# A change to a kernel

A Trainium2 kernel in Tile. Each change is traced through the code before it is run; then its result is given, and at the end why.

## The inputs

From the reference program:

~~~python
D_MODEL = 1024
BATCH = 1
SEQ = 256
DEPTH = 2
HEAD_DIM = 64
N_HEADS_DIL = D_MODEL // 128
N_HEADS_FOX = D_MODEL // 128
BRANCH_W = N_HEADS_DIL * HEAD_DIM
D_SSM = BRANCH_W
SSM_GROUP = 16
N_SSM_GROUPS = D_SSM // SSM_GROUP
SSM_STATE = 64
DT_MIN = 1e-3
DT_MAX = 1e-1
DIL_PATTERNS = ((128, 1), (512, 4), (2048, 16))
ROPE_THETA = 500000.0
ROPE_DIM = HEAD_DIM // 4
Q_BLOCK = 128
N_MEM = 256
N_HEADS_X = 4
HEAD_DIM_X = D_MODEL // N_HEADS_X
D_FF = 2816
N_EXPERTS = 8
TOP_K = 2
D_FF_EXPERT = 1408
N_DENSE = (DEPTH + 1) // 2
N_MOE = DEPTH // 2
N_BRANCH = 3
DEEPNORM_ALPHA = (2 * DEPTH) ** 0.25
DEEPNORM_BETA = (8 * DEPTH) ** -0.25
LN_EPS = 1e-5
IN_SPLITS = (D_SSM, 3 * BRANCH_W, 3 * BRANCH_W, N_HEADS_FOX, N_BRANCH * D_MODEL)
N_IN = sum(IN_SPLITS)
kernel_name = "hybrid_s5_dilated_fox_moe_deepnorm"
F32 = jnp.float32
~~~

The reference program's inputs, by name, type and shape:

~~~text
x: float32 [1, 256, 1024]
mem: float32 [1, 256, 1024]
positions: int32 [1, 256]
w_in: float32 [2, 1024, 6664]
b_forget: float32 [2, 8]
ssm_lambda_re: float32 [2, 32, 64]
ssm_lambda_im: float32 [2, 32, 64]
ssm_log_dt: float32 [2, 32]
ssm_b_re: float32 [2, 32, 64, 16]
ssm_b_im: float32 [2, 32, 64, 16]
ssm_c_re: float32 [2, 32, 16, 64]
ssm_c_im: float32 [2, 32, 16, 64]
ssm_d: float32 [2, 512]
w_glu: float32 [2, 512, 512]
w_branch: float32 [2, 3, 512, 1024]
w_mix_out: float32 [2, 1024, 1024]
ln_mix_g: float32 [2, 1024]
ln_mix_b: float32 [2, 1024]
w_xq: float32 [2, 1024, 1024]
w_xk: float32 [2, 1024, 1024]
w_xv: float32 [2, 1024, 1024]
w_xo: float32 [2, 1024, 1024]
ln_x_g: float32 [2, 1024]
ln_x_b: float32 [2, 1024]
ffn_w_gate: float32 [1, 1024, 2816]
ffn_w_up: float32 [1, 1024, 2816]
ffn_w_down: float32 [1, 2816, 1024]
moe_w_router: float32 [1, 1024, 8]
moe_b_router: float32 [1, 8]
moe_w_gate: float32 [1, 8, 1024, 1408]
moe_w_up: float32 [1, 8, 1024, 1408]
moe_w_down: float32 [1, 8, 1408, 1024]
ln_ffn_g: float32 [2, 1024]
ln_ffn_b: float32 [2, 1024]
~~~

## The kernel

This version passes the check below. Parts that the changes do not touch are left out, as marked.

~~~python
import math
import concourse.bass as bass
import concourse.tile as tile
from concourse import mybir
from concourse.masks import make_identity
F32 = mybir.dt.float32
F32R = mybir.dt.float32r
I32 = mybir.dt.int32
U32 = mybir.dt.uint32
AF = mybir.ActivationFunctionType
ALU = mybir.AluOpType
AX = mybir.AxisListType
PSUM = bass.MemoryType.PSUM
P = 128
D = 1024
KT = 8
S = 256
NT = 2
# ... lines 19 to 22 left out
NPIECE = 16
# ... lines 24 to 43 left out
class Trunk:
# ... lines 45 to 62 left out
    def after(self, units, fn):
        self.later.append([units, fn])
# ... lines 65 to 76 left out
        for _ in gen:
            pass
    def run(self):
# ... lines 80 to 84 left out
            tc.tile_pool(name="slot", bufs=18) as self.slots,
            tc.tile_pool(name="mm", bufs=3, space=PSUM) as self.mm,
            tc.tile_pool(name="aux", bufs=5, space=PSUM) as self.aux,
        ):
            self.make_plan()
            self.ident = self.const.tile([P, P], F32, name="ident")
# ... lines 91 to 102 left out
    def slot(self, shape, dt=F32, name="slot"):
        return self.slots.tile(shape, dt, name=name, tag="slot")
    def bank(self, pool, name="bank"):
        return pool.tile([P, 512], F32, name=name, tag=pool.name)
    def work(self, shape, name, dt=F32):
        return self.small.tile(shape, dt, name=name, tag="work", bufs=8)
    def sm(self, shape, name, dt=F32, bufs=2):
        return self.small.tile(shape, dt, name=name, tag=name, bufs=bufs)
    def make_plan(self):
        a = self.a
        def ws(w, k, c0, c1):
# ... lines 114 to 128 left out
        for l in range(DEPTH):
# ... lines 130 to 132 left out
            ws(w, 8, OFF_U, OFF_U + BW)
            if l == 0:
                ws(a["w_xk"][0], 8, 0, D)
            ws(w, 8, OFF_FOX, OFF_FOX + 2 * BW)
            xs(w, OFF_DIL, OFF_DIL + 3 * BW)
            for n in (2, 1):
                ws(w, 8, OFF_G + n * D, OFF_G + (n + 1) * D)
                ws(wb[n], 4, 0, D)
            ws(w, 8, OFF_G, OFF_G + BW)
            ws(a["w_glu"][l], 4, 0, BW)
            ws(w, 8, OFF_G + BW, OFF_G + D)
            ws(wb[0], 4, 0, D)
            down(a["w_mix_out"][l], KT)
            xs(a["w_xv"][l], 0, 512)
            ws(a["w_xq"][l], 8, 0, D)
            xs(a["w_xv"][l], 512, D)
            down(a["w_xo"][l], KT)
            if l == 0:
                ws(a["w_xk"][1], 8, 0, D)
            if l % 2 == 0:
                for c in range(0, DFF, 256):
                    ws(a["ffn_w_gate"][l // 2], 8, c, c + 256)
                    ws(a["ffn_w_up"][l // 2], 8, c, c + 256)
# ... lines 156 to 162 left out
    def load_raw(self, item):
        src, k, n = item
        t = self.slot([P, k, n], name="raw")
        self.nc.sync.dma_start(t, src)
        return t
    def prefetch(self, end):
        while self.issued < min(len(self.plan), end):
# ... lines 170 to 175 left out
    def split(self, raw, keep=False):
        k, n = raw.shape[1], raw.shape[2]
        if keep:
            t = self.slot([P, 2, k, n], F32R, name="split")
        else:
            t = self.splits.tile([P, 2, k, n], F32R, name="split", tag="split")
        self.nc.scalar.copy(t[:, 0], raw)
        self.nc.vector.tensor_sub(t[:, 1], raw, t[:, 0].bitcast(F32))
        return t[:, 0], t[:, 1]
    def parts(self, dst, ps, scale=1.0):
        self.nc.scalar.mul(dst[0], ps, scale)
        hi = dst[0].bitcast(F32)
        if scale == 1.0:
            self.nc.vector.tensor_sub(dst[1], ps, hi)
        else:
            self.nc.vector.scalar_tensor_tensor(dst[1], ps, scale, hi, op0=ALU.mult, op1=ALU.subtract)
    def mm3(self, ps, left, right, first, last):
        (lh, ll), (rh, rl) = left, right
        mm = self.nc.tensor.matmul
        mm(ps, lh, rh, start=first, stop=False)
        mm(ps, lh, rl, start=False, stop=False)
        mm(ps, ll, rh, start=False, stop=last)
    def gemm_ws(self, chunks, k, mov, evac):
        w = 1024 // k
        pair = 0
        for _ in range(chunks):
            raw = self.next_raw()
            n = raw.shape[2]
            ps = None
            for c in range(0, n, w):
                wh, wl = self.split(raw[:, :, c:c + w])
                for j in range(0, w, P):
                    f = (c + j) // P
                    if f % 2 == 0:
                        ps = self.bank(self.mm).rearrange("p (a b) -> p a b", a=2)
# ... lines 211 to 217 left out
    def gemm_xs(self, groups, stat, evac, mid=None):
        for g in range(groups):
            ps, held = None, []
            for half in range(2):
                raw = self.next_raw()
                n = raw.shape[2]
                if ps is None:
                    ps = [self.bank(self.mm)[:, :n] for _ in range(NT)]
                def one(t, k, parts):
                    for j in range(2):
                        s = slice(t * P, t * P + P)
                        self.mm3(ps[t], (stat[0][:, k + j, s], stat[1][:, k + j, s]),
                                 (parts[0][:, j], parts[1][:, j]), k + j == 0, k + j == KT - 1)
                for c in range(0, 4, 2):
                    parts = self.split(raw[:, c:c + 2])
                    k = half * 4 + c
                    if mid:
                        held.append((k, parts))
# ... lines 236 to 247 left out
    def banks4(self, name):
        b = [self.bank(self.mm, name) for _ in range(3)] + [self.bank(self.aux, name)]
        return [b[0:2], b[2:4]]
    def gemm_down(self, k, stat, last=3):
        ps = self.banks4("down")
        def one(t, n, kk, parts):
            s = slice(n * 512, n * 512 + 512)
            self.mm3(ps[t][n], stat(kk, t), (parts[0][:, 0, s], parts[1][:, 0, s]), kk == 0, kk == k - 1)
        tail = []
        for i in range(0, k, 2):
            raw = self.next_raw()
            for j in range(raw.shape[1]):
                parts = self.split(raw[:, j:j + 1], k - last <= i + j < k - 3)
                if i + j >= k - last:
                    tail.append((i + j, parts))
# ... lines 263 to 273 left out
    def make_constants(self):
# ... lines 275 to 279 left out
        df = self.slot([P, 4, 384], F32, name="distf")
        nc.vector.tensor_copy(df[:, 0], d)
        nc.vector.tensor_scalar(self.causal, df[:, 0], 0.0, NEG, op0=ALU.is_lt, op1=ALU.mult)
        self.tri = c.tile([P, S], F32, name="tri")
        nc.gpsimd.memset(self.tri, 1.0)
        nc.gpsimd.affine_select(self.tri, self.tri, pattern=[[1, S]], compare_op=ALU.is_ge, fill=0.0,
# ... lines 286 to 288 left out
        pf = c.tile([P, 2], F32, name="pf")
        nc.vector.tensor_copy(pf[:, 0:1], pi[:, 0:1])
        self.fsel = fs = c.tile([32, 5], F32, name="fsel")
        for b in range(1, 4):
            nc.vector.tensor_scalar(fs[:, b:b + 1], pf[:32, 0:1], 8.0 * b, None, op0=ALU.is_ge)
        nc.vector.tensor_scalar(fs[:, 0:1], fs[:, 1:2], -1.0, 1.0, op0=ALU.mult, op1=ALU.add)
        for b in range(1, 3):
            nc.vector.tensor_sub(fs[:, b:b + 1], fs[:, b:b + 1], fs[:, b + 1:b + 2])
        nc.vector.tensor_scalar_mul(fs[:, 4:5], fs[:, 0:1], -1.0)
        self.fwt = fw = c.tile([32, 6], F32, name="fwt")
        nc.vector.tensor_copy(fw[:, 0:2], fs[:, 2:4])
        nc.vector.tensor_add(fw[:, 2:3], fs[:, 0:1], fs[:, 1:2])
        nc.vector.tensor_scalar_mul(fw[:, 3:5], fs[:, 0:2], -1.0)
        nc.vector.tensor_add(fw[:, 5:6], fs[:, 2:3], fs[:, 3:4])
        fi = c.tile([32, 2, 8], I32, name="fi")
        nc.gpsimd.iota(fi[:, 0], pattern=[[-1, 8]], base=16, channel_multiplier=1)
        nc.vector.tensor_single_scalar(fi[:, 1], fi[:, 0], 7, op=ALU.bitwise_and)
        self.fmask = c.tile([32, 8], F32, name="fmask")
        nc.vector.tensor_copy(self.fmask, fi[:, 1])
        nc.vector.tensor_scalar(self.fmask, self.fmask, 0.0, None, op0=ALU.is_equal)
        self.neghalf = c.tile([P, 1], F32, name="neghalf")
        nc.gpsimd.memset(self.neghalf, -0.5)
        self.bforget = c.tile([P, DEPTH, NH], F32, name="bforget")
        src = self.a["b_forget"]
        nc.sync.dma_start(self.bforget, bass.AP(tensor=src.tensor, offset=src.offset,
                                                ap=[[0, P], [1, DEPTH * NH]]))
        yield
        nc.vector.tensor_single_scalar(pi[:, 1:2], pi[:, 0:1], 16, op=ALU.bitwise_and)
        nc.vector.tensor_copy(pf[:, 1:2], pi[:, 1:2])
        self.gmask = c.tile([P, 4], F32, name="gmask")
# ... lines 319 to 324 stand in the diff
            nc.vector.tensor_single_scalar(di, d, m, op=ALU.bitwise_and)
            nc.vector.tensor_copy(df[:, 2], di)
            nc.vector.scalar_tensor_tensor(df[:, 1], df[:, 2], 0.0, df[:, 1],
                                           op0=ALU.is_equal, op1=ALU.add)
        yield
        self.dilbias = c.tile([P, 384], F32, name="dilbias")
        nc.vector.tensor_scalar(df[:, 2], df[:, 1], 0.0, NEG, op0=ALU.is_equal, op1=ALU.mult)
        for m in (2.0, 3.0):
            nc.vector.tensor_scalar(df[:, 3], df[:, 1], m, math.log(m), op0=ALU.is_equal, op1=ALU.mult)
            nc.vector.tensor_add(df[:, 2], df[:, 2], df[:, 3])
        nc.vector.tensor_add(self.dilbias, df[:, 2], self.causal)
        self.rope_tables()
    def sincos(self, ang, sin, cosm1, w):
        nc = self.nc
        nc.vector.tensor_scalar(w, ang, 1.0 / (2 * math.pi), MAGIC, op0=ALU.mult, op1=ALU.add)
        nc.vector.tensor_scalar_add(w, w, -MAGIC)
        for part in (TWO_PI_HI, TWO_PI_MID, TWO_PI_LO):
            nc.vector.scalar_tensor_tensor(ang, w, -part, ang, op0=ALU.mult, op1=ALU.add)
        nc.vector.tensor_scalar(ang, ang, PI_SAFE, -PI_SAFE, op0=ALU.min, op1=ALU.max)
        nc.scalar.activation(sin, ang, AF.Sin)
        nc.scalar.activation(w, ang, AF.Sin, scale=0.5)
        nc.vector.scalar_tensor_tensor(cosm1, w, -2.0, w, op0=ALU.mult, op1=ALU.mult)
# ... lines 347 to 366 left out
    def to_features(self, src, t, dst):
        nc = self.nc
        for h in range(2):
            ps = self.bank(self.aux, "tp").rearrange("p (a b) -> p a b", a=4)
            for i in range(4):
                k = 4 * h + i
                nc.tensor.transpose(ps[:, i], src[:, k * P:(k + 1) * P], self.ident)
            self.parts([m[:, 4 * h:4 * h + 4, t * P:t * P + P] for m in dst], ps)
    def x_features(self, t):
        if t == 0:
            self.xt = self.new_features("xt")
        self.to_features(self.x[:, t], t, self.xt)
    def new_features(self, name):
        return (self.slot([P, KT, S], F32R, name=name + "h"), self.slot([P, KT, S], F32R, name=name + "l"))
    def load_x(self):
        self.x = self.slot([P, NT, D], name="x")
        src = self.a["x"].rearrange("o (t p) d -> p (o t) d", p=P)
        for t in range(NT):
            for h in range(2):
                s = slice(h * 512, h * 512 + 512)
                self.nc.sync.dma_start(self.x[:, t, s], src[:, t, s])
            self.prefetch(t + 1)
    def load_gb(self, g, b):
        gb = self.slot([P, 2, D], name="gb")
        for i, src in enumerate((g, b)):
            self.nc.sync.dma_start(gb[:, i], bass.AP(tensor=src.tensor, offset=src.offset,
                                                     ap=[[0, P], [1, D]]))
        return gb
    def residual(self, ps, t):
        for n in range(2):
            s = slice(n * 512, n * 512 + 512)
            self.nc.vector.scalar_tensor_tensor(self.x[:, t, s], self.x[:, t, s], ALPHA, ps[n],
                                                op0=ALU.mult, op1=ALU.add)
    def normalize(self, t, gb):
        nc = self.nc
        x = self.x[:, t]
        st = self.sm([P, 2, 6], "lnst")
        for n in range(2):
            nc.vector.bn_stats(st[:, n], x[:, n * 512:n * 512 + 512])
        mv = self.sm([P, 2], "lnmv")
        nc.vector.bn_aggr(mv, st.rearrange("p a b -> p (a b)"))
        rs = self.sm([P, 2], "lnrs")
        nc.vector.tensor_scalar_add(rs[:, 0:1], mv[:, 1:2], LN_EPS)
        nc.gpsimd.tensor_tensor(rs[:, 1:2], rs[:, 0:1], self.neghalf, op=ALU.pow)
        for n in range(2):
            s = slice(n * 512, n * 512 + 512)
            nc.vector.scalar_tensor_tensor(x[:, s], x[:, s], mv[:, 0:1], gb[:, 0, s],
                                           op0=ALU.subtract, op1=ALU.mult)
            nc.vector.scalar_tensor_tensor(x[:, s], x[:, s], rs[:, 1:2], gb[:, 1, s],
                                           op0=ALU.mult, op1=ALU.add)
    def add_norm(self, ps, gb, t):
        self.residual(ps[t], t)
        self.normalize(t, gb)
    def ssm_params(self):
        nc, c, a = self.nc, self.const, self.a
        n = DEPTH * NPIECE
        rows = self.work([n, 3, P], "lamrows")
        nc.sync.dma_start(rows[:, 0], a["ssm_lambda_re"].rearrange("l (i g) s -> (l i) (g s)", g=2))
        nc.sync.dma_start(rows[:, 1], a["ssm_lambda_im"].rearrange("l (i g) s -> (l i) (g s)", g=2))
        ldt = self.sm([n, 2], "ldt", bufs=1)
        nc.sync.dma_start(ldt, a["ssm_log_dt"].rearrange("l (i g) -> (l i) g", g=2))
        drow = self.work([DEPTH * 4, P], "drow")
        nc.sync.dma_start(drow, a["ssm_d"].rearrange("l (k p) -> (l k) p", p=P))
        nc.vector.tensor_copy(rows[:, 2].rearrange("p (g s) -> p g s", g=2),
                              ldt[:, :, None].to_broadcast([n, 2, 64]))
        yield
        ps = self.bank(self.aux, "lam")
        for j in range(3):
            nc.tensor.transpose(ps[:, j * n:(j + 1) * n], rows[:, j], self.ident[:n, :n])
        nc.tensor.transpose(ps[:, 3 * n:3 * n + 8], drow, self.ident[:8, :8])
        lam = self.work([P, 16, n], "lamw")
        nc.vector.tensor_copy(lam[:, 0:3].rearrange("p a b -> p (a b)"), ps[:, :3 * n])
# ... lines 439 to 466 stand in the diff
        nc.vector.reciprocal(den, den)
        yield
        self.quo = c.tile([P, 2, n], F32, name="quo")
        nc.vector.tensor_mul(t1, nr, lre)
        nc.vector.tensor_mul(t2, ni, lim)
        nc.vector.tensor_add(t1, t1, t2)
        nc.vector.tensor_mul(self.quo[:, 0], t1, den)
        nc.vector.tensor_mul(t1, ni, lre)
# ... lines 475 to 621 stand in the diff
        self.gelup = gp = self.slot([P, 2, 4, S], F32R, name="gelup")
        y = uy[:, 1]
        for k in range(0, 4, 2):
            ks = slice(k, k + 2)
            nc.vector.tensor_mul(w[:, 0, ks], y[:, ks], y[:, ks])
            nc.vector.tensor_scalar(w[:, 0, ks], w[:, 0, ks], 0.044715, 1.0, op0=ALU.mult, op1=ALU.add)
            nc.vector.tensor_mul(w[:, 0, ks], w[:, 0, ks], y[:, ks])
            nc.scalar.activation(w[:, 1, ks], w[:, 0, ks], AF.Tanh, scale=GELU_C)
            nc.vector.scalar_tensor_tensor(w[:, 0, ks], w[:, 1, ks], 1.0, y[:, ks], op0=ALU.add, op1=ALU.mult)
            nc.scalar.mul(gp[:, 0, ks], w[:, 0, ks], 0.5)
            nc.vector.scalar_tensor_tensor(gp[:, 1, ks], w[:, 0, ks], 0.5, gp[:, 0, ks].bitcast(F32),
                                           op0=ALU.mult, op1=ALU.subtract)
            yield
    def few_weights(self, src):
        nc = self.nc
        w = self.sm([P, KT, 8], "wfew", bufs=1)
        nc.sync.dma_start(w, src.rearrange("(k p) n -> p k n", p=P))
        wp = self.slot([P, 2, KT, 16, 8], F32R, name="wfewp")
        wide = w[:, :, None, :].to_broadcast([P, KT, 16, 8])
        nc.scalar.copy(wp[:, 0], wide)
        nc.vector.tensor_sub(wp[:, 1], wide, wp[:, 0].bitcast(F32))
        return wp.rearrange("p a k r n -> p a k (r n)")
    def few_outputs(self, wp, s):
        ps = self.bank(self.aux, "few")[:, :s.stop - s.start]
# ... lines 646 to 649 left out
        self.nc.scalar.copy(z, ps[:8])
        return z
    def forget_bias(self, l):
        nc = self.nc
        wp = self.few_weights(self.a["w_in"][l][:, OFF_F:OFF_F + NH])
        yield
        zt = self.few_outputs(wp, slice(0, S))
        yield
        ps = self.bank(self.aux, "flog")
        for t in range(NT):
            nc.tensor.transpose(ps[:, t * NH:(t + 1) * NH], zt[:, t * P:(t + 1) * P], self.ident[:8, :8])
        w = self.sm([P, 6, NT, NH], "fw", bufs=1)
        z, e, u, d, lg, m = (w[:, j] for j in range(6))
        nc.vector.tensor_add(z, ps[:, :NT * NH].rearrange("p (t h) -> p t h", t=NT),
                             self.bforget[:, l][:, None, :].to_broadcast([P, NT, NH]))
        nc.vector.scalar_tensor_tensor(e, z, -1.0, z, op0=ALU.mult, op1=ALU.min)
        nc.scalar.activation(e, e, AF.Exp)
# ... lines 667 to 675 left out
        lf = self.sm([P, NT, 4, NH], "lf", bufs=1)
        for j in range(4):
            nc.vector.scalar_tensor_tensor(lf[:, :, j], z, 0.0, lg, op0=ALU.min, op1=ALU.subtract)
        yield
        yield
        pc = self.bank(self.aux, "fcum")[:32, :S]
        nc.tensor.matmul(pc, lf[:, 0].rearrange("p j h -> p (j h)"), self.tri, start=True, stop=False)
        nc.tensor.matmul(pc[:, P:S], lf[:, 1].rearrange("p j h -> p (j h)"), self.tri[:, :P],
# ... lines 684 to 686 left out
        nc.scalar.copy(ch, pc)
        nc.vector.tensor_sub(cl, pc, ch.bitcast(F32))
        fq = self.sm([32, S], "fq", bufs=1)
        fk = self.sm([32, S], "fk", F32R, bufs=1)
        for i, dst in ((0, fq), (3, fk)):
            w = self.work([32, S], "fcw")
            nc.vector.tensor_scalar(w, ch.bitcast(F32), self.fwt[:, i:i + 1], self.fwt[:, i + 2:i + 3],
                                    op0=ALU.mult, op1=ALU.add)
            nc.vector.scalar_tensor_tensor(dst, cl, self.fwt[:, i + 1:i + 2], w, op0=ALU.mult, op1=ALU.add)
        self.forget = (fq, fk)
        yield
    def heads(self, qk, v, yt, bias, forget=False):
        nc = self.nc
        spans = ((0, slice(0, P)), (1, slice(P, 384)))
        st, py = {}, {}
        def weights(h):
            hp, j = h // 2, h % 2
            r = slice(64 * j, 64 * j + 64)
            q, k = qk[r, 0, hp], qk[r, 1, hp]
            ps = self.bank(self.aux, "sc")
            if forget:
                fq = self.work([32, S], "fqh", F32R)
                nc.gpsimd.tensor_scalar(fq, self.forget[0], self.fmask[:, h:h + 1], None, op0=ALU.mult)
            for t, cs in spans:
                ts = slice(t * P, t * P + P)
                nk = P * (t + 1)
                nc.tensor.matmul(ps[:, cs], q[:, ts], k[:, :nk], start=True, stop=not forget,
                                 tile_position=(r.start, 0))
                if forget:
                    nc.tensor.matmul(ps[:, cs], fq[:, ts], self.forget[1][:, :nk], start=False, stop=True)
            p = self.work([P, 512], "p")
            mx = self.sm([P, 6], "mx", bufs=4)
            for t, cs in spans:
                nc.vector.tensor_tensor_reduce(p[:, cs], ps[:, cs], bias[:, cs], -1.0, 3e38, op0=ALU.add,
                                               op1=ALU.min, accum_out=mx[:, t:t + 1])
            for t, cs in spans:
                nc.scalar.activation(p[:, cs], p[:, cs], AF.Exp, bias=mx[:, t:t + 1], scale=-1.0,
                                     accum_out=mx[:, 2 + t:3 + t])
            nc.vector.reciprocal(mx[:, 4:6], mx[:, 2:4])
            for t, cs in spans:
                nc.scalar.mul(p[:, cs], p[:, cs], mx[:, 4 + t:5 + t])
            return p
        def turn(p):
            pt = self.bank(self.aux, "pt")
            for c in range(3):
                nc.tensor.transpose(pt[:, c * P:(c + 1) * P], p[:, c * P:(c + 1) * P], self.ident)
            pts = self.work([P, 512], "pts")
            nc.scalar.copy(pts[:, :384], pt[:, :384])
            return pts
        def values(h, pts):
            hp, j = h // 2, h % 2
            r = slice(64 * j, 64 * j + 64)
            if j == 0:
                py[hp] = self.bank(self.aux, "py")
            o = py[hp]
            vs = slice(h * HD, (h + 1) * HD)
            nc.tensor.matmul(o[r, :S], v[:, 0, vs], pts[:, :S], start=True, stop=False,
                             tile_position=(0, r.start))
            nc.tensor.matmul(o[r, P:S], v[:, 1, vs], pts[:, S:384], start=False, stop=True,
                             tile_position=(0, r.start))
            if j == 1:
                nc.scalar.copy(yt[:, 0, hp], o[:, :S])
                nc.vector.tensor_sub(yt[:, 1, hp], o[:, :S], yt[:, 0, hp].bitcast(F32))
        for i in range(NH + 3):
# ... lines 751 to 756 left out
            yield
    def rope(self, dq, t):
        nc = self.nc
        v = dq[:, t].rearrange("p (h e) -> p h e", e=HD)
        x1, x2 = v[:, :, :8], v[:, :, 8:16]
        cc = self.rcos[:, t][:, None, :].to_broadcast([P, 16, 8])
        ss = self.rsin[:, t][:, None, :].to_broadcast([P, 16, 8])
        w = self.work([P, 4, 16, 8], "rope")
        nc.vector.tensor_mul(w[:, 0], x1, cc)
        nc.vector.tensor_mul(w[:, 1], x2, ss)
        nc.vector.tensor_mul(w[:, 2], x2, cc)
        nc.vector.tensor_mul(w[:, 3], x1, ss)
        nc.vector.tensor_sub(x1, w[:, 0], w[:, 1])
        nc.vector.tensor_add(x2, w[:, 2], w[:, 3])
    def dil_features(self, dq, dqk, j, h):
        nc = self.nc
        ps = self.bank(self.aux, "dqt").rearrange("p (a b) -> p a b", a=2)
        for i in range(2):
            c = j * BW + (2 * h + i) * P
            for t in range(NT):
                nc.tensor.transpose(ps[:, i, t * P:(t + 1) * P], dq[:, t, c:c + P], self.ident)
        if j == 0:
            nc.scalar.mul(dqk[:, 0, 2 * h:2 * h + 2], ps, HD ** -0.5)
        else:
            nc.scalar.copy(dqk[:, 1, 2 * h:2 * h + 2], ps)
    def branch(self, n, yt, gate):
        nc = self.nc
        def evac(pair, ps):
            fs = slice(2 * pair, 2 * pair + 2)
            if n == 2:
                nc.vector.scalar_tensor_tensor(self.merged[:, fs], gate[:, fs], 1.0, ps, op0=ALU.add, op1=ALU.mult)
                return
            w = self.work([P, 2, S], "brw")
            nc.vector.scalar_tensor_tensor(w, gate[:, fs], 1.0, ps, op0=ALU.add, op1=ALU.mult)
            nc.vector.tensor_add(self.merged[:, fs], self.merged[:, fs], w)
            if n == 0:
                mh, ml = self.mergedp
                nc.scalar.mul(mh[:, fs], self.merged[:, fs], 0.5)
                nc.vector.scalar_tensor_tensor(ml[:, fs], self.merged[:, fs], 0.5, mh[:, fs].bitcast(F32),
                                               op0=ALU.mult, op1=ALU.subtract)
        self.gemm_ws(2, 4, (yt[:, 0], yt[:, 1]), evac)
    def gates(self, gate, first, chunks):
        self.gemm_ws(chunks, 8, self.xt, lambda j, ps: self.nc.scalar.activation(
            gate[:, 2 * (first + j):2 * (first + j) + 2], ps, AF.Tanh, scale=0.5))
    def mixer(self, l):
        nc = self.nc
        def ssm_all():
            if l == 0:
                yield from self.ssm_params()
                yield from self.ssm_layer_params(0)
            yield from self.ssm_steps(l)
        self.x_features(0)
        vv = self.slot([P, 2, NT, BW], name="vv")
        if l == 0:
            ssm = self.side(ssm_all(), .5)
        self.gemm_xs(1, self.xt, lambda g, t, ps: nc.scalar.copy(vv[:, 0, t], ps),
                     mid=lambda: self.x_features(1))
        if l == 0:
            self.load_mem()
            for t in range(NT):
                self.after(2 + t, lambda t=t: self.to_features(self.mem[:, t], t, self.mt))
        self.uy = self.slot([P, 2, 4, S], name="uy")
        if l == 1:
            fb = self.side(self.forget_bias(l), 1)
        self.gemm_ws(2, 8, self.xt, lambda j, ps: nc.scalar.copy(self.uy[:, 0, 2 * j:2 * j + 2], ps))
# ... lines 822 to 824 left out
        if l == 1:
            ssm = self.side(ssm_all(), 0.6)
        else:
            self.rate(ssm, .9)
        if l == 0:
            self.kt = self.cross_keys()
        fqk = self.slot([P, 2, 4, S], name="fqk")
        def evac_fqk(j, ps):
            if j < 2:
                nc.scalar.mul(fqk[:, 0, 2 * j:2 * j + 2], ps, HD ** -0.5)
            else:
                nc.scalar.copy(fqk[:, 1, 2 * j - 4:2 * j - 2], ps)
        self.gemm_ws(4, 8, self.xt, evac_fqk)
        self.finish(fb)
        ytf = self.slot([P, 2, 4, S], F32R, name="ytf")
        fox = self.side(self.heads(fqk, vv[:, 0], ytf, self.causal, True), 0.9)
        dq = self.slot([P, NT, D], name="dq")
        for j in range(2):
            self.gemm_xs(1, self.xt, lambda g, t, ps: nc.scalar.copy(dq[:, t, j * BW:(j + 1) * BW], ps))
        for t in range(NT):
            self.rope(dq, t)
        dqk = self.slot([P, 2, 4, S], name="dqk")
        for i in range(4):
            self.after(2 + i // 2, lambda i=i: self.dil_features(dq, dqk, i % 2, i // 2))
        self.gemm_xs(1, self.xt, lambda g, t, ps: nc.scalar.copy(vv[:, 1, t], ps))
        self.flush()
        self.finish(fox)
        ytd = self.slot([P, 2, 4, S], F32R, name="ytd")
        dil = self.side(self.heads(dqk, vv[:, 1], ytd, self.dilbias), 0.9)
        gate = self.slot([P, KT, S], name="gate")
        self.gates(gate, 0, 4)
        self.merged = self.slot([P, KT, S], name="merged")
        self.branch(2, ytf, gate)
        gate = self.slot([P, KT, S], name="gate")
        self.gates(gate, 0, 4)
        self.finish(dil)
        self.branch(1, ytd, gate)
        gate = self.slot([P, KT, S], name="gate")
        self.gates(gate, 0, 2)
        self.finish(ssm)
        yts = self.slot([P, 2, 4, S], F32R, name="yts")
        w, gp = self.gelu, self.gelup
        def evac_glu(j, ps):
            fs = slice(2 * j, 2 * j + 2)
            nc.scalar.activation(w[:, 1, fs], ps, AF.Tanh, scale=0.5)
            nc.vector.scalar_tensor_tensor(w[:, 0, fs], w[:, 1, fs], 1.0, w[:, 0, fs], op0=ALU.add, op1=ALU.mult)
            nc.scalar.mul(yts[:, 0, fs], w[:, 0, fs], 0.25)
            nc.vector.scalar_tensor_tensor(yts[:, 1, fs], w[:, 0, fs], 0.25, yts[:, 0, fs].bitcast(F32),
                                           op0=ALU.mult, op1=ALU.subtract)
        self.gemm_ws(1, 4, (gp[:, 0], gp[:, 1]), evac_glu)
# ... lines 875 to 884 stand in the diff
        self.flush()
        return ps, gb
    def load_mem(self):
        self.mem = self.slot([P, NT, D], name="mem")
        self.nc.sync.dma_start(self.mem, self.a["mem"].rearrange("o (t p) d -> p (o t) d", p=P))
        self.mt = self.new_features("mt")
    def norm_during(self, ps, gb):
        self.add_norm(ps, gb, 0)
        self.after(1, lambda: self.add_norm(ps, gb, 1))
        self.after(3, lambda: self.x_features(0))
        self.after(6, lambda: self.x_features(1))
    def cross_keys(self):
        kt = self.new_features("xk")
        self.gemm_ws(4, 8, self.mt, lambda j, ps: self.parts([m[:, 2 * j:2 * j + 2] for m in kt], ps))
        return kt
    def cross(self, l, ps, gb):
        nc = self.nc
        vx = [self.slot([P, NT, D], F32R, name="xv") for _ in range(2)]
        def values(g):
            s = slice(g * 512, g * 512 + 512)
            self.gemm_xs(1, self.mt, lambda _, t, ps: self.parts([m[:, t, s] for m in vx], ps))
        self.norm_during(ps, gb)
# ... lines 907 to 910 left out
        at = self.new_features("at")
        st = {}
        def weights(h):
            ps = self.bank(self.aux, "xsc").rearrange("p (t m) -> p t m", t=NT)
# ... lines 915 to 918 left out
            mx = self.sm([P, 8], "xmx", bufs=4)
# ... lines 920 to 922 left out
            for t in range(NT):
                nc.scalar.activation(p[:, t * S:(t + 1) * S], ps[:, t], AF.Exp, bias=mx[:, 2 + t:3 + t],
# ... lines 925 to 929 left out
        def turn(h):
            p = st[h]
            pt = self.bank(self.aux, "xpt").rearrange("p (m q) -> p m q", m=2)
            for t in range(NT):
                for m in range(2):
                    nc.tensor.transpose(pt[:, m, t * P:(t + 1) * P], p[:, t * S + m * P:t * S + (m + 1) * P],
                                        self.ident)
            st[h] = [self.work([P, 2, S], "pts", F32R) for _ in range(2)]
            self.parts(st[h], pt)
        def combine(h):
            pts = st.pop(h)
            po = self.bank(self.aux, "xo").rearrange("p (i q) -> p i q", i=2)
# ... lines 942 to 945 left out
            hs = slice(2 * h, 2 * h + 2)
            self.parts([m[:, hs] for m in at], po)
        def evac(h, ps):
            self.parts([m[:, 2 * h:2 * h + 2] for m in qt], ps, 256 ** -0.5)
            self.after(2, lambda: weights(h))
            self.after(4, lambda: turn(h))
# ... lines 952 to 959 left out
        ps = self.gemm_down(KT, lambda k, t: tuple(m[:, k, t * P:t * P + P] for m in at), last=(3, 3)[l])
        return ps, gb
    def ffn(self, l, ps, gb):
# ... lines 963 to 968 left out
        for j in range(DFF // 256):
            if j % 2 == 0:
                hts.append(self.slot([P, 2, 4, S], F32R, name="ht"))
            if j == 5:
                setup = self.side(self.ssm_layer_params(1), 0.6)
            ht, f = hts[-1], slice(2 * (j % 2), 2 * (j % 2) + 2)
            sil = self.work([P, 2, S], "sil")
            self.gemm_ws(1, 8, self.xt, lambda _, ps: nc.scalar.activation(sil, ps, AF.Silu))
            hf = self.work([P, 2, S], "hf")
            self.gemm_ws(1, 8, self.xt, lambda _, ps: nc.vector.tensor_mul(hf, sil, ps))
            nc.scalar.copy(ht[:, 0, f], hf)
# ... lines 980 to 984 left out
        ps = self.gemm_down(DFF // P, stat, last=5)
        for t in range(NT):
            self.add_norm(ps, gb, t)
    def route(self, l):
        nc, i = self.nc, l // 2
        wp = self.few_weights(self.a["moe_w_router"][i])
        brt = self.sm([P, NE], "brt", bufs=1)
        src = self.a["moe_b_router"][i]
        nc.sync.dma_start(brt, bass.AP(tensor=src.tensor, offset=src.offset, ap=[[0, P], [1, NE]]))
        io = self.sm([P, 8], "io8", bufs=1)
        nc.gpsimd.iota(io, pattern=[[1, 8]], base=0, channel_multiplier=0, allow_small_or_imprecise_dtypes=True)
        yield
        self.key = self.sm([P, NT, NE], "key", bufs=1)
        self.gate = self.sm([P, NT, NE], "gate", bufs=1)
        sel = self.sm([P, NT, NE], "sel", bufs=1)
        pr = self.bank(self.aux, "rank")
        picks = []
        for t in range(NT):
            zt = self.few_outputs(wp, slice(t * P, t * P + P))
            ps = self.bank(self.aux, "rlog")[:, :NE]
            nc.tensor.transpose(ps, zt, self.ident[:8, :8])
            w = self.sm([P, 6, NE], "rw", bufs=2)
            ix = self.sm([P, NE], "rix", U32, bufs=2)
# ... lines 1008 to 1015 left out
            picks.append(w)
            yield
# ... lines 1018 to 1022 left out
        yield
        nc.tensor.matmul(pr[:, 2 * NE:3 * NE], self.tri[:, P:], sel[:, 0], start=True, stop=False)
        nc.tensor.matmul(pr[:, 2 * NE:3 * NE], self.tri[:, P:], sel[:, 1], start=False, stop=True)
        mxc = self.sm([P, 1], "mxc", bufs=1)
        nc.vector.tensor_reduce(mxc, pr[:, 2 * NE:3 * NE], AX.X, ALU.max)
        self.most = self.sm([P, 1], "most", I32, bufs=1)
        nc.vector.tensor_copy(self.most, mxc)
        for t, w in enumerate(picks):
            top, o1, o2, g = w[:, 1], w[:, 3], w[:, 4], w[:, 5]
            nc.vector.tensor_sub(g[:, 0:1], top[:, 1:2], top[:, 0:1])
            nc.scalar.activation(g[:, 1:2], g[:, 0:1], AF.Exp)
# ... lines 1034 to 1037 left out
            nc.vector.scalar_tensor_tensor(self.gate[:, t], o2, g[:, 4:5], o1, op0=ALU.mult, op1=ALU.add)
    def gather(self, e, base):
# ... lines 1040 to 1045 left out
        xg = (self.slot([P, KT, 2 * P], F32R, name="xgh"), self.slot([P, KT, 2 * P], F32R, name="xgl"))
        for k in range(0, KT, 2):
            ps = self.bank(self.aux, "xg").rearrange("p (a b) -> p a b", a=2)
            for i in range(2):
                for n, (t, part) in enumerate(((0, 0), (0, 1), (1, 0), (1, 1))):
                    nc.tensor.matmul(ps[:, i], self.xp[part][:, t, (k + i) * P:(k + i + 1) * P],
                                     sel[:, t].rearrange("p j s -> p (j s)"), start=n == 0, stop=n == 3)
            nc.scalar.copy(xg[0][:, k:k + 2], ps)
            nc.vector.tensor_sub(xg[1][:, k:k + 2], ps, xg[0][:, k:k + 2].bitcast(F32))
        return xg, sel
    def places(self, sel, e):
        nc = self.nc
        st = self.work([P, S], "selt", F32R)
        ps = self.bank(self.aux, "selt")
        for t in range(NT):
            nc.tensor.transpose(ps[:, t * P:(t + 1) * P], sel[:, t, e % 2].bitcast(F32), self.ident)
# ... lines 1062 to 1064 left out
        nc.scalar.copy(st, ps[:, :S])
        gs = self.sm([P, 1], "gslot", bufs=3)
# ... lines 1067 to 1141 left out
    def moe(self, l, ps, gb):
# ... lines 1143 to 1174 left out
        dst = self.out.rearrange("o (t p) d -> p (o t) d", p=P)
# ... lines 1176 to 1199 left out
~~~

## The check

Each version is built for the chip and then run in the instruction-level simulator with its race detector on. The run must end, and the outputs must be finite and agree with the reference within bounds. A version can fail by a data race, a semaphore race, a deadlock, NaN or inf, wrong values, a read of memory that it has not written, or a refusal by the build. The simulator fills memory that was never written with NaN and refuses most reads of bytes that still belong to an earlier tile. Tile gives a tile its slot at its first write; tiles of one tag take their slots in the order in which the code first writes them, while other ready work may be reordered; a deadlock over slots is found when the kernel is built. The race detector takes semaphore waits and drains, with what follows from them, as order. Queue order serves between TensorE's matmuls and transposes, except in the row-tile case below; on another engine it does not order a compute instruction's write after an earlier compute instruction's read, whatever the distance. It also counts as data races, when nothing orders them, two engines on one PSUM bank and 32-partition quadrant, reads included; two matmuls from different row tiles of one tiling mode into one bank and quadrant; and two Pool instructions in which different Q7 cores both read or both write the same 16 partitions, the cores being counted from each operand's start partition. A wait on an engine's compute instruction covers its earlier compute instructions. Most reads of SBUF or PSUM bytes last written under another tensor's name are refused, padding included.

## Change 1, to the kernel above

~~~diff
--- before.py
+++ after.py
@@ -319,6 +319,11 @@
         nc.vector.tensor_scalar(self.gmask[:, 0:1], pf[:, 1:2], 0.0, None, op0=ALU.is_equal)
         nc.vector.tensor_scalar(self.gmask[:, 1:2], pf[:, 1:2], 0.0, None, op0=ALU.is_gt)
         nc.vector.tensor_scalar_mul(self.gmask[:, 2:4], self.gmask[:, 0:2], -1.0)
+        self.hmask = c.tile([P, 2], F32, name="hmask")
+        nc.vector.tensor_scalar(self.hmask[:, 0:1], pf[:, 0:1], 64.0, None, op0=ALU.is_lt)
+        nc.vector.tensor_scalar(self.hmask[:, 1:2], pf[:, 0:1], 64.0, None, op0=ALU.is_ge)
+        self.cb = c.tile([P, 4, P], F32, name="cb")
+        nc.gpsimd.memset(self.cb, 0.0)
         di = self.work([P, 384], "disti", I32)
         nc.vector.tensor_scalar(df[:, 1], df[:, 0], 128.0, None, op0=ALU.is_le)
         for m in (3, 15):
@@ -439,28 +444,28 @@
         self.dskip = c.tile([P, DEPTH * 4], F32, name="dskip")
         nc.vector.tensor_copy(self.dskip, ps[:, 3 * n:3 * n + 8])
         lre, lim, dt, are, ang, sn, cm, w, th, e1, e2, den, t1, t2, nr, ni = (lam[:, j] for j in range(16))
-        self.rad = c.tile([P, n], F32, name="rad")
+        rad = self.sm([P, n], "rad", bufs=1)
         nc.scalar.activation(dt, dt, AF.Exp)
         nc.vector.tensor_mul(are, lre, dt)
         nc.vector.tensor_mul(ang, lim, dt)
-        nc.scalar.activation(self.rad, are, AF.Exp)
+        nc.scalar.activation(rad, are, AF.Exp)
         nc.vector.tensor_scalar(t1, are, 1.0, -1.0, op0=ALU.min, op1=ALU.max)
         nc.scalar.activation(th, t1, AF.Tanh, scale=0.5)
         nc.vector.tensor_scalar(t2, th, -1.0, 1.0, op0=ALU.mult, op1=ALU.add)
         nc.vector.reciprocal(t2, t2)
         nc.vector.scalar_tensor_tensor(e1, th, 2.0, t2, op0=ALU.mult, op1=ALU.mult)
-        nc.vector.tensor_scalar_add(e2, self.rad, -1.0)
+        nc.vector.tensor_scalar_add(e2, rad, -1.0)
         small = self.sm([P, n], "small", I32, bufs=1)
         nc.vector.tensor_tensor(small, t1, are, op=ALU.is_equal)
         nc.vector.copy_predicated(e2, small, e1)
         yield
         self.sincos(ang, sn, cm, w)
-        self.ph = c.tile([P, 2, n], F32, name="ph")
-        nc.vector.tensor_scalar_add(self.ph[:, 0], cm, 1.0)
-        nc.vector.tensor_copy(self.ph[:, 1], sn)
-        nc.vector.tensor_mul(nr, e2, self.ph[:, 0])
+        ph = self.sm([P, 2, n], "ph", bufs=1)
+        nc.vector.tensor_scalar_add(ph[:, 0], cm, 1.0)
+        nc.vector.tensor_copy(ph[:, 1], sn)
+        nc.vector.tensor_mul(nr, e2, ph[:, 0])
         nc.vector.tensor_add(nr, nr, cm)
-        nc.vector.tensor_mul(ni, self.rad, sn)
+        nc.vector.tensor_mul(ni, rad, sn)
         nc.vector.tensor_mul(den, lre, lre)
         nc.vector.tensor_mul(t1, lim, lim)
         nc.vector.tensor_add(den, den, t1)
@@ -475,147 +480,158 @@
         nc.vector.tensor_mul(t2, nr, lim)
         nc.vector.tensor_sub(t1, t1, t2)
         nc.vector.tensor_mul(self.quo[:, 1], t1, den)
-        yield
+        self.lam = c.tile([P, 2, n], F32, name="lam")
+        self.ph2 = c.tile([P, 2, n], F32, name="ph2")
+        self.rad2 = c.tile([P, n], F32, name="rad2")
+        nc.vector.tensor_mul(self.lam, ph, rad[:, None, :].to_broadcast([P, 2, n]))
+        nc.vector.tensor_mul(self.rad2, rad, rad)
+        self.double_angle(self.ph2, ph)
+        yield
+    def double_angle(self, dst, ph):
+        nc = self.nc
+        q = self.sm(list(ph.shape), f"dbl{ph.shape[2]}")
+        nc.vector.tensor_add(q[:, 0], ph[:, 0], ph[:, 1])
+        nc.vector.tensor_sub(q[:, 1], ph[:, 0], ph[:, 1])
+        nc.vector.tensor_mul(dst[:, 0], q[:, 0], q[:, 1])
+        nc.vector.scalar_tensor_tensor(dst[:, 1], ph[:, 0], 2.0, ph[:, 1], op0=ALU.mult, op1=ALU.mult)
+    def complex_mul(self, dst, src, p, w, conj=False):
+        nc = self.nc
+        a, b = src.shape[2], src.shape[3]
+        ws = []
+        for j in range(2):
+            x = w[:, j, :2 * a * b].rearrange("p (j a b) -> p j a b", j=2, b=b)
+            nc.vector.tensor_mul(x, src, p[:, j][:, None, :, None].to_broadcast([P, 2, a, b]))
+            ws.append(x)
+        sub, add = (ALU.add, ALU.subtract) if conj else (ALU.subtract, ALU.add)
+        nc.vector.tensor_tensor(dst[:, 0], ws[0][:, 0], ws[1][:, 1], op=sub)
+        nc.vector.tensor_tensor(dst[:, 1], ws[0][:, 1], ws[1][:, 0], op=add)
     def ssm_layer_params(self, l):
         nc, a = self.nc, self.a
         cols = slice(l * NPIECE, (l + 1) * NPIECE)
-        bn = self.slot([P, 4, NPIECE, 16], name="bn")
+        bc = self.slot([P, 4, 512], name="ssmbc")
+        bn, x0, x1 = (bc[:, i].rearrange("p (j i c) -> p j i c", j=2, c=16) for i in range(3))
+        cn = bc[:, 3].rearrange("p (j k s) -> p j k s", j=2, k=4)
         for j, k in enumerate(("ssm_b_re", "ssm_b_im")):
             nc.sync.dma_start(bn[:, j], a[k][l].rearrange("(i g) s c -> (g s) i c", g=2))
-        cn = self.slot([P, 2, 4, 64], name="cn")
         for j, k in enumerate(("ssm_c_re", "ssm_c_im")):
             nc.sync.dma_start(cn[:, j], a[k][l].rearrange("(k x) c s -> (x c) k s", k=4))
-        bz = self.slot([P, 2, NPIECE, 32], name="bz")
-        nc.gpsimd.memset(bz, 0.0)
-        mats = self.slot([P, 4, 4, P], name="mats")
-        yield
-        fr = self.quo[:, 0, cols][:, :, None].to_broadcast([P, NPIECE, 16])
-        fi = self.quo[:, 1, cols][:, :, None].to_broadcast([P, NPIECE, 16])
-        for j, (first, second, op) in enumerate(((0, 1, ALU.subtract), (1, 0, ALU.add))):
-            nc.vector.tensor_mul(bn[:, 2], bn[:, first], fr)
-            nc.vector.tensor_mul(bn[:, 3], bn[:, second], fi)
-            for g in range(2):
-                r = slice(64 * g, 64 * g + 64)
-                nc.vector.tensor_tensor(bz[r, j, :, 16 * g:16 * g + 16], bn[r, 2], bn[r, 3], op=op)
-            yield
-        for j in range(2):
+        w = self.slot([P, 2, 4 * S], name="ssmtmp")
+        lam = self.lam[:, :, cols]
+        yield
+        self.complex_mul(x0, bn, self.quo[:, :, cols], w)
+        yield
+        self.complex_mul(x1, x0, lam, w)
+        yield
+        bz = self.slot([P, 4, NPIECE, 2, 16], name="bz")
+        for g in range(2):
+            for i in range(2):
+                nc.scalar.activation(bz[:, 2 * i:2 * i + 2, :, g], (x0, x1)[i], AF.Copy, scale=self.hmask[:, g:g + 1])
+        bt = self.slot([P, 4, 4, P], name="ssmb")
+        yield
+        for j in range(4):
             ps = self.bank(self.aux, "btp")
             for k in range(4):
                 nc.tensor.transpose(ps[:, k * P:(k + 1) * P],
-                                    bz[:, j, 4 * k:4 * k + 4].rearrange("p i c -> p (i c)"), self.ident)
-            nc.scalar.copy(mats[:, j].rearrange("p k s -> p (k s)"), ps)
+                                    bz[:, j, 4 * k:4 * k + 4].rearrange("p i g c -> p (i g c)"), self.ident)
+            nc.scalar.copy(bt[:, j].rearrange("p k s -> p (k s)"), ps)
+            if j % 2 == 1:
+                yield
         cz = self.slot([P, 2, 4, P], name="cz")
         for j in range(2):
             for g in range(2):
-                nc.vector.tensor_scalar_mul(cz[:, j, :, 64 * g:64 * g + 64], cn[:, j],
-                                            self.gmask[:, 2 * j + g:2 * j + g + 1])
+                nc.scalar.activation(cz[:, j, :, 64 * g:64 * g + 64], cn[:, j], AF.Copy,
+                                     scale=self.gmask[:, 2 * j + g:2 * j + g + 1])
+        ct = self.slot([P, 2, 2, NPIECE, 32], name="ssmct")
         yield
         for j in range(2):
             ps = self.bank(self.aux, "ctp")
             for k in range(4):
                 nc.tensor.transpose(ps[:, k * P:(k + 1) * P], cz[:, j, k], self.ident)
-            nc.scalar.copy(mats[:, 2 + j].rearrange("p k s -> p (k s)"), ps)
-        yield
-        ec = self.slot([P, NPIECE, P], name="ec")
-        es = self.slot([P, NPIECE, P], name="es")
-        pw = self.sm([P, 2, NPIECE], "pw", bufs=2)
-        nc.vector.tensor_copy(pw, self.ph[:, :, cols])
-        nc.gpsimd.memset(ec[:, :, 0:1], 1.0)
-        nc.gpsimd.memset(es[:, :, 0:1], 0.0)
-        w = self.slot([P, 2, NPIECE, 64], name="phw")
+            nc.scalar.copy(ct[:, 0, j].rearrange("p i c -> p (i c)"), ps)
+        yield
+        ps = self.bank(self.aux, "cb")
+        for i in range(NPIECE):
+            r = slice(32 * (i % 4), 32 * (i % 4) + 32)
+            for j in range(2):
+                nc.tensor.matmul(ps[r, 32 * (i // 4):32 * (i // 4) + 32], bz[:, j, i].rearrange("p g c -> p (g c)"),
+                                 ct[:, 0, j, i], start=j == 0, stop=j == 1, tile_position=(0, r.start))
+        for q in range(4):
+            r = slice(32 * q, 32 * q + 32)
+            nc.scalar.copy(self.cb[r, :, r], ps[r, :P].rearrange("p (k c) -> p k c", k=4))
+        yield
+        self.complex_mul(ct[:, 1], ct[:, 0], lam, w, conj=True)
+        yield
+        ee = [self.slot([P, 2, 8, P], name="ssme") for _ in range(2)]
+        for e in ee:
+            nc.gpsimd.memset(e[:, 0, :, 0:1], 1.0)
+            nc.gpsimd.memset(e[:, 1, :, 0:1], 0.0)
+        pw = self.ph2[:, :, cols]
         m = 1
         while m < P:
-            halves = (slice(0, 8), slice(8, 16)) if m > 16 else (slice(0, 16),)
-            for h in halves:
-                n = h.stop - h.start
-                pc = pw[:, 0, h][:, :, None].to_broadcast([P, n, m])
-                psn = pw[:, 1, h][:, :, None].to_broadcast([P, n, m])
-                w0, w1 = w[:, 0, h, :m], w[:, 1, h, :m]
-                nc.vector.tensor_mul(w0, ec[:, h, :m], pc)
-                nc.vector.tensor_mul(w1, es[:, h, :m], psn)
-                nc.vector.tensor_sub(ec[:, h, m:2 * m], w0, w1)
-                if m > 32:
-                    yield
-                nc.vector.tensor_mul(w0, es[:, h, :m], pc)
-                nc.vector.tensor_mul(w1, ec[:, h, :m], psn)
-                nc.vector.tensor_add(es[:, h, m:2 * m], w0, w1)
+            for h, e in enumerate(ee):
+                self.complex_mul(e[:, :, :, m:2 * m], e[:, :, :, :m], pw[:, :, 8 * h:8 * h + 8], w)
                 if m > 16:
                     yield
-            p2 = self.sm([P, 2, NPIECE], "pw", bufs=2)
-            q = self.sm([P, 2, NPIECE], "pwq", bufs=2)
-            nc.vector.tensor_add(q[:, 0], pw[:, 0], pw[:, 1])
-            nc.vector.tensor_sub(q[:, 1], pw[:, 0], pw[:, 1])
-            nc.vector.tensor_mul(p2[:, 0], q[:, 0], q[:, 1])
-            nc.vector.scalar_tensor_tensor(p2[:, 1], pw[:, 0], 2.0, pw[:, 1], op0=ALU.mult, op1=ALU.mult)
-            pw = p2
             m *= 2
+            if m < P:
+                p2 = self.sm([P, 2, NPIECE], "pw", bufs=2)
+                self.double_angle(p2, pw)
+                pw = p2
             if m > 2:
                 yield
-        self.ssm[l] = dict(mats=mats, ec=ec, es=es, step=pw)
+        self.ssm[l] = bt, ct, ee
     def ssm_steps(self, l):
         nc = self.nc
-        mats, ec, es, step = (self.ssm[l][k] for k in ("mats", "ec", "es", "step"))
+        bt, ct, ee = self.ssm[l]
         uy = self.uy
-        def output(g, w):
-            k = g // 2
-            for q in range(2):
-                r = slice(32 * ((2 * g + q) % 4), 32 * ((2 * g + q) % 4) + 32)
-                for i, (j, x) in enumerate(((2, 0), (3, 1), (3, 2), (2, 3))):
-                    nc.tensor.matmul(py[r, :S], mats[:, j, k, r], w[:, x, q].rearrange("p a t -> p (a t)"),
-                                     start=i == 0, stop=i == 3, tile_position=(0, r.start))
-            if g % 2 == 1:
-                nc.vector.scalar_tensor_tensor(uy[:, 1, k], uy[:, 0, k],
-                                               self.dskip[:, l * 4 + k:l * 4 + k + 1], py[:, :S],
-                                               op0=ALU.mult, op1=ALU.add)
+        ue = uy[:, 0].rearrange("p k (c m) -> p k m c", m=2)
+        def output(k, s):
+            py = self.bank(self.aux, "ssmy").rearrange("p (m c) -> p m c", c=P)
+            rows = [slice(32 * q, 32 * q + 32) for q in range(4)]
+            nc.tensor.matmul(py[:, 0], self.cb[:, k], ue[:, k, 0], start=True, stop=False)
+            for m, dst, src in ((0, slice(1, P), slice(0, P - 1)), (1, slice(0, P), slice(0, P))):
+                for j in range(2):
+                    for q, r in enumerate(rows):
+                        nc.tensor.matmul(py[r, m, dst], ct[:, 1 - m, j, 4 * k + q], s[:, j, q, src],
+                                         start=m == 1 and j == 0, stop=j == 1, tile_position=(0, r.start))
+            nc.vector.scalar_tensor_tensor(uy[:, 1, k].rearrange("p (c m) -> p m c", m=2), ue[:, k],
+                                           self.dskip[:, l * 4 + k:l * 4 + k + 1], py[:, :2],
+                                           op0=ALU.mult, op1=ALU.add)
         last = None
-        for g in range(8):
-            k = g // 2
-            w = self.slot([P, 4, 2, 2, P], name="ssmw")
-            pcs = slice(2 * g, 2 * g + 2)
-            phase = []
-            for q in range(2):
-                i = 2 * g + q
-                r = slice(32 * (i % 4), 32 * (i % 4) + 32)
-                bu = self.bank(self.aux, "bu").rearrange("p (j t) -> p j t", j=2)
+        for k in range(4):
+            v = self.slot([P, 2, 2, 4, P], name="ssmw")
+            bu = [self.bank(self.aux, "bu").rearrange("p (j i c) -> p j i c", j=2, c=P) for _ in range(2)]
+            for q in range(4):
+                r = slice(32 * q, 32 * q + 32)
                 for j in range(2):
-                    nc.tensor.matmul(bu[:, j], mats[r, j, k], uy[r, 0, k], start=True, stop=True,
-                                     tile_position=(r.start, 0))
-                bu = bu.rearrange("p j (b t) -> p j b t", b=2)
-                cc = ec[:, i:i + 1, None, :].to_broadcast([P, 2, 2, P])
-                ss = es[:, i:i + 1, None, :].to_broadcast([P, 2, 2, P])
-                phase.append((cc, ss))
-                nc.vector.tensor_mul(w[:, 0:2, q], bu, cc)
-                nc.vector.tensor_mul(w[:, 2:4, q], bu, ss)
-            nc.vector.tensor_add(w[:, 0], w[:, 0], w[:, 3])
-            nc.vector.tensor_sub(w[:, 1], w[:, 1], w[:, 2])
+                    for lag in range(2):
+                        nc.tensor.matmul(bu[q % 2][:, j, q // 2], bt[r, 2 * lag + j, k], ue[r, k, 1 - lag],
+                                         start=lag == 0, stop=lag == 1, tile_position=(r.start, 0))
+            e = ee[k // 2][:, :, 4 * (k % 2):4 * (k % 2) + 4]
+            cc, ss = (e[:, j:j + 1].to_broadcast([P, 2, 4, P]) for j in range(2))
+            for b in range(2):
+                nc.vector.tensor_mul(v[:, 0, :, b::2], bu[b], cc[:, :, b::2])
+                nc.vector.tensor_mul(v[:, 1, :, b::2], bu[b], ss[:, :, b::2])
+            yield
+            nc.vector.tensor_add(v[:, 0, 0], v[:, 0, 0], v[:, 1, 1])
+            nc.vector.tensor_sub(v[:, 0, 1], v[:, 0, 1], v[:, 1, 0])
             yield
             if last:
                 output(*last)
-            cs = self.sm([P, 2, 2, 2], "carry", bufs=2)
-            for b in range(2):
-                for q in range(2):
-                    r = self.rad[:, l * NPIECE + 2 * g + q:l * NPIECE + 2 * g + q + 1].to_broadcast([P, P])
-                    for j in range(2):
-                        nc.vector.tensor_tensor_scan(
-                            w[:, 2 + j, q, b], r, w[:, j, q, b],
-                            0.0 if b == 0 else cs[:, 0, j, q:q + 1], op0=ALU.mult, op1=ALU.add)
-                if b == 0:
-                    end = w[:, 2:4, :, 0, P - 1]
-                    sc = step[:, 0, pcs][:, None, :].to_broadcast([P, 2, 2])
-                    sn = step[:, 1, pcs][:, None, :].to_broadcast([P, 2, 2])
-                    nc.vector.tensor_mul(cs[:, 0], end, sc)
-                    nc.vector.tensor_mul(cs[:, 1], end, sn)
-                    nc.vector.tensor_sub(cs[:, 0, 0], cs[:, 0, 0], cs[:, 1, 1])
-                    nc.vector.tensor_add(cs[:, 0, 1], cs[:, 0, 1], cs[:, 1, 0])
+            for q in range(4):
+                i = l * NPIECE + 4 * k + q
+                rad = self.rad2[:, i:i + 1].to_broadcast([P, P])
+                for j in range(2):
+                    nc.vector.tensor_tensor_scan(v[:, 1, j, q], rad, v[:, 0, j, q], 0.0, op0=ALU.mult, op1=ALU.add)
+                if q == 1:
+                    yield
             yield
-            if g % 2 == 0:
-                py = self.bank(self.aux, "ssmy")
-            for q, (cc, ss) in enumerate(phase):
-                nc.vector.tensor_mul(w[:, 0:2, q], w[:, 2:4, q], cc)
-                nc.vector.tensor_mul(w[:, 2, q], w[:, 2, q], ss[:, 0])
-                nc.vector.scalar_tensor_tensor(w[:, 3, q], w[:, 3, q], -1.0, ss[:, 0],
-                                               op0=ALU.mult, op1=ALU.mult)
-            last = (g, w)
+            nc.vector.tensor_mul(v[:, 0], v[:, 1], cc)
+            nc.vector.tensor_mul(v[:, 1], v[:, 1], ss)
+            yield
+            nc.vector.tensor_sub(v[:, 0, 0], v[:, 0, 0], v[:, 1, 1])
+            nc.vector.tensor_add(v[:, 0, 1], v[:, 0, 1], v[:, 1, 0])
+            last = (k, v[:, 0])
             yield
         output(*last)
         self.gelu = w = self.slot([P, 2, 4, S], name="gelu")
@@ -875,10 +891,9 @@
         self.gates(gate, 2, 2)
         self.mergedp = self.new_features("mg")
         self.branch(0, yts, gate)
-        if l == 1:
-            self.load_mem()
-            for t in range(NT):
-                self.after(1 + t, lambda t=t: self.to_features(self.mem[:, t], t, self.mt))
+        self.load_mem()
+        for t in range(NT):
+            self.after(1 + t, lambda t=t: self.to_features(self.mem[:, t], t, self.mt))
         gb = self.load_gb(self.a["ln_mix_g"][l], self.a["ln_mix_b"][l])
         mp = self.mergedp
         ps = self.gemm_down(KT, lambda k, t: tuple(m[:, k, t * P:t * P + P] for m in mp))
~~~

### Trace

1. The hunks, in order.
- Constants: new `hmask` [128,2] and `cb` [128,4,128], the latter zeroed by a GpSimd memset.
- `ssm_params`: `rad` and `ph` become `sm` tiles with bufs=1. New const tiles are `lam`, `ph2` and `rad2`. New helpers are `double_angle` and `complex_mul`.
- `ssm_layer_params`: the slot tiles are now `bc`, `w`, `bz`, `bt`, `cz`, `ct` and two `ee`. The aux banks are "btp" x4, "ctp" x2 and "cb".
- `ssm_steps`: 4 trips instead of 8. Each trip takes one `v` slot and two aux banks `bu` that four row tiles share. `output` takes one aux bank `py`.
- `mixer`: the second `load_mem()` now runs for both layers.

2. Constants. `pf[:, 0:1]` is written before the first `yield`, so `hmask` reads written data. `cb` is fully written by the memset. The scalar copies later overwrite the diagonal blocks `cb[r, :, r]`, and Tile tracks those writes. Both close here.

3. `ssm_params`. `rad` and `ph` are read only inside this function, by `self.lam`, `self.rad2` and `double_angle(self.ph2, ph)`. The tags are "dbl32" for n=32 and "dbl16" later, each with bufs=2, and each tile dies within its call. The identity cos2θ = (c+s)(c−s), sin2θ = 2cs matches the four lines.

4. Slot sizes per partition.
- `bc`: 4·512·4 = 8192 B
- `w`: 2·1024·4 = 8192 B
- `bz`: 4·16·2·16·4 = 8192 B
- `bt`: 8192 B
- `cz`: 4096 B
- `ct`: 2·2·16·32·4 = 8192 B
- `ee`: 2·8·128·4 = 8192 B each
- `v`: 2·2·4·128·4 = 8192 B

The existing `[P, KT, S]` tiles are 8192 B, so the slot does not grow. The long-lived set goes from three (`mats`, `ec`, `es`) to four (`bt`, `ct`, two `ee`). The lines that pace the side generators are left out, so the peak against bufs=18 cannot be formed. A slot deadlock stays possible but is not shown.

5. `complex_mul` scratch, `w[:, j, :2*a*b]` with 1024 available.
- `x0` and `x1`: 2·16·16 = 512.
- `ct`: 2·16·32 = 1024.
- `ee` at m=64: 2·8·64 = 1024.

All fit, the last two exactly. `bn`, `x0`, `x1` and `cn` are four disjoint 512-element rows of `bc`, each written before its read. The four activations cover `bz` for both `i` and both `g`.

6. Bank "cb". Trip i=0 writes partitions 0–31, columns 0–31, with start at j=0 and accumulation at j=1. Trip i=4 writes the same quadrant at columns 32–63. Its start clears the bits of the quadrant, but the group of i=0 is finished and its data stays. Trip i=15 writes partitions 96–127, columns 96–127. Every tile position has row 0, so only column tiles differ. The copies read columns 0–127, all written. No conflict arises here.

7. `bu` matmuls, trip k=0. The line is `nc.tensor.matmul(bu[q % 2][:, j, q // 2], bt[r, 2 * lag + j, k], ue[r, k, 1 - lag], ..., tile_position=(r.start, 0))`. The stationary operand is [32,128], so each output spans all 128 partitions and all four quadrants of its bank.
- q=0: row tile 0, bank `bu[0]`, columns 0–127 (j=0) and 256–383 (j=1), four matmuls.
- q=1: row tile 32, bank `bu[1]`, the same columns.
- q=2: row tile 64, bank `bu[0]`, columns 128–255 and 384–511.
- q=3: row tile 96, bank `bu[1]`, likewise.

8. What orders q=0 against q=2 in `bu[0]`? The old code took `bu = self.bank(self.aux, "bu")` inside the q loop, one bank per row tile, and that line is gone. Now two row tiles of the same 32-row mode write one bank in the same quadrants.

The Trainium skill, "PSUM — Partial Sum Buffer", states that different row tiles cannot access one bank at the same time and that software must synchronise them. It also states that a different address in the same bank and quadrant still collides. Tile gives two TensorE instructions on one tile queue order only, and the check does not accept queue order across row tiles. The four q=1 matmuls that sit between do not add a wait on completion.

9. Could a wait intervene? The q=2 matmuls read `bt[64:96, ...]` and `ue[64:96, ...]`. These come from the ScalarE copies into `bt` and `uy`, the same instructions that feed q=0, and none of them follows from the q=0 matmuls. The VectorE reads `tensor_mul(v[:, 0, :, b::2], bu[b], ...)` are written after the whole q loop. No `yield` stands inside the loop, and no drain or barrier appears. The columns of q=0 and q=2 are disjoint, so no write-after-write on bytes exists either. Nothing orders the pair, and the same holds for q=1 against q=3 in `bu[1]`, on every trip k=0 to 3 in both layers. This is the conflict the detector counts as a data race.

10. Accumulation bits in `bu`. Each (q, j) group is start at lag 0 and stop at lag 1, back to back. A later start clears bits of finished groups only. The reads map `b::2` to q = b and b+2, which matches `bu[q % 2][:, j, q // 2]`. The values would be consistent apart from the collision.

11. `output`. The first matmul starts over 128 partitions and writes columns 0–127. The m=0 matmuls add into columns 1–127 with `start=False`, where the bits are set. The m=1, j=0 matmuls start per quadrant at columns 128–255, after the m=0 groups have finished. All have row position 0. The VectorE read `py[:, :2]` covers columns 0–255, all written, with one PSUM input.

12. The mathematics. With s_c the state at t=2c+1, the recurrence is s_c = λ²s_{c−1} + B·u_{2c+1} + λB·u_{2c}, which matches `bt[2*lag + j]` against `ue[1 - lag]`. The even output is Re(Cλ·s_{c−1}) + Re(CB)·u. `ct[:, 0, 1]` holds −Ci through `gmask[:, 2:4]`. With conj=True the first part is Cr·lr + (−Ci)·li and the second is (−Ci)·lr − Cr·li, which are Re(Cλ) and −Im(Cλ). The signs agree.

13. `self.cb` for layer 1 is rewritten inside `ffn`, after `finish(ssm)` of layer 0, so the reads precede it in program order. The extra `load_mem()` for l=0 makes fresh `mem` and `mt` tiles. The `after` callbacks fill them before `self.flush()`, and `cross` reads them later. It adds three slot allocations and releases the first `mt` earlier.

14. Weighing. A refusal over an access pattern or a slot deadlock at build would come first, but no printed line establishes either. The unordered row-tile pairs in `bu[0]` and `bu[1]` are present on every schedule and are met on the first trip of `ssm_steps(0)`. The forecast is a data race, a PSUM bank conflict between row tiles 0 and 64.

Verdict before the run: it fails with a data race (chance of passing: 7 in 100).

### Result

The version failed with a data race.

~~~text
PsumBankConflict: PSUM bank conflict (core 0): PE WRITE(bu_1503) and the earlier PE WRITE(bu_1503) both use PSUM bank 5, partitions 0-31, and nothing orders them: the earlier instruction is PE instruction #790 and engine PE is only synchronized with PE instructions through #756. PSUM collision: two Tensor Engine matmuls from different row tiles (stationary operands at SBUF partitions 0 and 64, tiling mode 32x128) write the same PSUM bank quadrant (partitions 0-127 and 0-127) without ordering. The PE array runs different row tiles of one tiling mode concurrently; on trn2 this is NRT error 1004 (PSUM_COLLISION) at 4 or more fp32 columns per matmul and silently wrong sums at 1-2 columns.
Prior Instruction I-1508 :  PE Matmult out=[dt.float32@bu_1503_set+256:[[512, 128], [1, 128]]] in=[dt.float32@uy_313_set:[[2048, 32], [2, 128]], dt.float32@ssmb_718_set+1536:[[2048, 32], [1, 128]]] start_tensor_calc=False stop_tensor_calc=True tile_size=(32, 128) tile_position=(0, 0) 
Current Instruction I-1513 :  PE Matmult out=[dt.float32@bu_1503_set+128:[[512, 128], [1, 128]]] in=[dt.float32@uy_313_set+131073:[[2048, 32], [2, 128]], dt.float32@ssmb_718_set+131072:[[2048, 32], [1, 128]]] start_tensor_calc=True stop_tensor_calc=False tile_size=(32, 128) tile_position=(64, 0) 
~~~

## Trying a fix

Steps 7 to 9 found this fault. I-1508 is q=0, j=1, lag 1 at column 256 of bu_1503; I-1513 is q=2, j=0, lag 0 at column 128, row tile 64. PE #790 has no wait after #756. Each row tile needs its own bank tile.

~~~diff
--- before.py
+++ after.py
@@ -601,16 +601,15 @@
         for k in range(4):
             v = self.slot([P, 2, 2, 4, P], name="ssmw")
-            bu = [self.bank(self.aux, "bu").rearrange("p (j i c) -> p j i c", j=2, c=P) for _ in range(2)]
+            e = ee[k // 2][:, :, 4 * (k % 2):4 * (k % 2) + 4]
+            cc, ss = (e[:, j:j + 1].to_broadcast([P, 2, 4, P]) for j in range(2))
             for q in range(4):
                 r = slice(32 * q, 32 * q + 32)
+                bu = self.bank(self.aux, "bu").rearrange("p (j c) -> p j c", c=P)
                 for j in range(2):
                     for lag in range(2):
-                        nc.tensor.matmul(bu[q % 2][:, j, q // 2], bt[r, 2 * lag + j, k], ue[r, k, 1 - lag],
+                        nc.tensor.matmul(bu[:, j], bt[r, 2 * lag + j, k], ue[r, k, 1 - lag],
                                          start=lag == 0, stop=lag == 1, tile_position=(r.start, 0))
-            e = ee[k // 2][:, :, 4 * (k % 2):4 * (k % 2) + 4]
-            cc, ss = (e[:, j:j + 1].to_broadcast([P, 2, 4, P]) for j in range(2))
-            for b in range(2):
-                nc.vector.tensor_mul(v[:, 0, :, b::2], bu[b], cc[:, :, b::2])
-                nc.vector.tensor_mul(v[:, 1, :, b::2], bu[b], ss[:, :, b::2])
+                nc.vector.tensor_mul(v[:, 0, :, q], bu[:, :2], cc[:, :, q])
+                nc.vector.tensor_mul(v[:, 1, :, q], bu[:, :2], ss[:, :, q])
             yield
             nc.vector.tensor_add(v[:, 0, 0], v[:, 0, 0], v[:, 1, 1])
~~~

Each bank now serves one row tile and is read before its tile ends; a reused slot makes the next row tile wait for those VectorE reads, which follow the matmuls. The four trips and the lag scheme stay. One bank is needed at a time instead of two, though VectorE multiplies per trip rise from four to eight. The first fault may have hidden a later one, in `output` or in the numbers, which is the main risk. Chance of passing: 84 in 100.

The patched version passed the check.

The pass confirms that the row-tile conflicts in both `bu` banks are gone and the values agree; the patched version was not run on a chip. The patch cures the fault and keeps the four-trip scheme, but gives up two row tiles sharing one bank. The forecast's "VectorE multiplies per trip rise from four to eight" counts only the reads of `bu`: with the two after the scan, six become ten. In the cause, "PE #790 has no wait after #756" should read that PE's waits reach only #756. Four bank tiles taken before the loop are another place, untested.

## Why change 1 failed

The rule comes from the Trainium skill, "PSUM — Partial Sum Buffer": different row tiles must not access one bank at the same time, and software must order them. The earlier kernel was protected by taking `bu` inside the q loop, one bank tile per row tile. On a chip, that skill page gives error 1004 at 4 or more fp32 columns when such writes overlap; these write 128 columns (not run on a chip).

The trace in hindsight. Steps 7 to 9 decided it, and they hold. Step 3 lists the readers of `rad` and `ph` incompletely: `tensor_scalar_add(e2, rad, -1.0)`, `tensor_mul(ni, rad, sn)` and `tensor_mul(nr, e2, ph[:, 0])` read them too, all inside `ssm_params`. Step 4 rested on left-out pacing lines; the build completed, so neither the slot deadlock nor the refusal of step 14 occurred. Step 9 took the writers of `uy` partly from calls whose bodies are cut. The second conflict, q=1 against q=3 in `bu[1]`, was not reported; the patched version removes it by the same lines. In step 11 no matmul adds to the m=0 columns after the m=1 start, although column 0 of `py` is written only by the matmul with `stop=False`; the check accepted that. Step 13 treats `mem` and `mt` alike, but the DMA in `load_mem` fills `mem`, and the `after` callbacks read `mem` and fill only `mt`. The patched version keeps the code of steps 6 and 11 to 13, and it ran to the end with values in bounds.

To carry over. When a change packs several matmul outputs into one PSUM bank, list the row of `tile_position` for each writer. Writers from different row tiles of one tiling mode that reach the same quadrant need separate PSUM tiles, or a wait or an explicit drain, even at disjoint columns.
